# A change to a kernel

A Trainium2 kernel in raw Bass. Each change is traced through the code before it is run; then its result is given, and at the end why.

## The inputs

From the reference program:

~~~python
D_MODEL = 1024
BATCH = 1
SEQ = 256
DEPTH = 1
GRID_W = 64
CTX_LEN = 256
N_MIXERS = 4
N_MOD = 6
EPS = 1e-6
FFN_HIDDEN = -(-8 * D_MODEL // (3 * 256)) * 256
GLA_HEADS = 4
GLA_QK = D_MODEL // 2
GLA_VD = D_MODEL
GLA_DK = GLA_QK // GLA_HEADS
GLA_DV = GLA_VD // GLA_HEADS
GLA_RANK = 16
GLA_GATE_NORM = 16.0
GLA_CHUNK = 64
GLA_IN = 2 * GLA_QK + GLA_VD + D_MODEL + 2 * GLA_RANK
HY_SHORT = 3
HY_BANDS = 16
HY_EMB = 1 + 2 * HY_BANDS
HY_FILTER_DIM = 64
HY_DECAY_TARGET = 1e-2
HY_FAST_DECAY = 0.3
HY_SLOW_DECAY = 1.5
ML_HEADS = 4
ML_INNER = 2 * D_MODEL
ML_DH = ML_INNER // ML_HEADS
ML_BLOCK = 4
ML_NBLOCKS = ML_INNER // ML_BLOCK
ML_CONV = 3
ML_CHUNK = 64
S5_GROUP = 16
S5_GROUPS = D_MODEL // S5_GROUP
S5_STATE = 64
S5_DT_MIN = 1e-3
S5_DT_MAX = 1e-1
N_GLA = (DEPTH + 3) // N_MIXERS
N_HY = (DEPTH + 2) // N_MIXERS
N_ML = (DEPTH + 1) // N_MIXERS
N_S5 = DEPTH // N_MIXERS
DEPTH_2 = 2
HEAD_DIM = 64
ROPE_THETA = 10000.0
RMS_EPS = 1e-6
QBLK = 128
NEG_INF = -1e30
def setup_inputs(seed=0):
    out = dict(first_inputs(seed))
    for name, value in second_inputs(seed + 1).items():
        if name != "x":
            out[name + "_2"] = value
    return out
def setup_inputs(seed=0):
    import zlib
    import numpy as np
    out = dict(_drawn_inputs(seed))
    spreads = {}
    factors = {'gla_norm_g': 5.087, 'ev_q_norm_2': 7.09, 'ev_kv_norm_2': 3.753}
    for name, (base, spread) in spreads.items():
        noise = np.random.default_rng([zlib.crc32(name.encode()), seed]).standard_normal(out[name].shape)
        drawn = base * np.exp(spread * noise) if base else spread * noise
        out[name] = jnp.asarray(drawn.astype(out[name].dtype))
    for name, factor in factors.items():
        out[name] = (out[name] * factor).astype(out[name].dtype)
    return out
~~~

## The kernel

This version passes the check below. Parts that the changes do not touch are left out, as marked.

~~~python
from contextlib import ExitStack
import numpy as np
import concourse.bass as bass
from concourse import mybir
ACT = mybir.ActivationFunctionType
ALU = mybir.AluOpType
F32 = mybir.dt.float32
F32R = mybir.dt.float32r
BF16 = mybir.dt.bfloat16
U32 = mybir.dt.uint32
AX = mybir.AxisListType.X
P = 128
SEQ = 256
NT = SEQ // P
D = 1024
KD = D // P
EPS = 1e-6
GRID = 64
GH, GDK, GDV, RANK, CHUNK = 4, 128, 256, 16, 64
GLA_QK, GLA_V = GH * GDK, GH * GDV
GATE_NORM = 16.0
FF = 2816
FFC = FF // P
# ... lines 24 to 26 left out
NA_H, MLA_H, OD_H = 8, 8, 16
NOPE, ROPE, QR, KVR = 64, 32, 256, 128
MQ = NOPE + ROPE
DFF = 4 * D
MLP_RING = 4
MLP_LOOPS = DFF // 256 // MLP_RING
OD_PAIRS = OD_H // 2
RPB = NA_H * 15 * 31
NEG = -1e30
C_ID, C_GM, C_NM, C_MR, C_OM, C_OR, C_PM = 0, 128, 384, 896, 1024, 2048, 2304
C_ALL = 2816
VA_C, VA_CC, VA_NG, VA_MB, VA_QN, VA_KN, VA_BG, VA_N = 0, 8, 16, 48, 96, 98, 99, 107
# ... lines 39 to 80 left out
def program(nc, a, out):
    with ExitStack() as ctx:
# ... lines 83 to 86 left out
        bank = [ctx.enter_context(nc.psum_tensor(f"bank{i}", [P, 512], F32)) for i in range(8)]
# ... lines 88 to 91 left out
        def over(name, where, at, words):
            return nc.alloc_sbuf_tensor_at(name, [P, words], F32R, offset=areas[where] + 4 * at)
        pool = area("weight_pool", POOL)
        work = area("work", 21504)
        hTs = area("hT", 4096)
        res = sb("residual", [P, NT, D])
        normed = area("normed", NT * D)
        xn = normed[:, :].rearrange("p (t d) -> p t d", t=NT)
# ... lines 100 to 106 left out
        gnrow = sb("gnrow", [P, GDV])
        stat = sb("stat", [P, 192])
        zero = sb("zero", [P, 512], BF16)
# ... lines 110 to 113 left out
        skew = nc.dram_tensor("bias_copies", (GRID, RPB), F32).ap()
# ... lines 115 to 171 left out
        act_a = view(work, 16384, 2, 512)
        act_s = view(work, 19456, 2, 512)
        hT2 = [view(over(f"hT_{w}", "hT", 2048 * i, 2048), 0, KD, SEQ) for i, w in enumerate(("high", "low"))]
        mid2 = [view(over(f"hidden_{w}", "work", 17408 + 1024 * i, 1024), 0, 2, 512) for i, w in enumerate(("high", "low"))]
        ffU = [[over(f"ffn_up{j}_{w}", "work", at + 2048 * i, 2048) for i, w in enumerate(("high", "low"))]
# ... lines 177 to 187 stand in the diff
        EV_CHUNKS = ((15616, 18432), (0, 15424), (2048, 18432), (4096, 15424), (6144, 18432), (8192, 0))
        evW = [[over(f"ev_w{i}_high", "work" if i < 5 else "normed", hi, SLOT), over(f"ev_w{i}_low", "weight_pool", lo, SLOT)] for i, (lo, hi) in enumerate(EV_CHUNKS)]
# ... lines 190 to 209 left out
        raw = view(work, 6144, 2, 256)
        odT = view(work, 12800, KD, SEQ)
        frow = consts[:, C_OM:C_OM + D]
        na_mask = view(consts, C_NM, NT, SEQ)
        mrope = view(consts, C_MR, NT, 2, ROPE)
        omask = view(consts, C_OM, NT, 512)
# ... lines 216 to 229 stand in the diff
            od_ps od_raw od_v rot_ready qkT_ps qkT_out out_ready
            w_used out_used act_chain dve_chain""".split()
        s = {n: sem(n) for n in names}
# ... lines 233 to 235 left out
        def plan(key, at, parts, free, ring=None):
            e = Load()
            size = sum(int(np.prod(sh)) for _, sh, _ in parts)
            assert at + size <= POOL, key
            e.at, e.size, e.parts, e.free = at, size, parts, free
            name = ring or f"w_{key}"
            if parts[0][2] is not None:
                if name not in landed:
                    landed[name] = [sem(name), 0]
                landed[name][1] += 16 * len(parts)
                e.sem, e.value = landed[name][0], landed[name][1]
            e.after = {}
            for b in loads:
                if b.at < at + size and at < b.at + b.size:
                    e.after[b.free[0]] = max(b.free[1], e.after.get(b.free[0], 0))
            loads.append(e)
            return e
        def pv(e, i=0):
            off, sh, _ = e.parts[i]
# ... lines 255 to 257 left out
        gout = a["gla_w_out"][0].rearrange("(k p) n -> p k n", p=P)
# ... lines 259 to 264 left out
        odin = a["od_w_in_2"][0].rearrange("(k p) (g j m c) -> p k g j m c", p=P, g=3, j=3, c=P)
        odo = a["od_w_o_2"][0].rearrange("(k p) n -> p k n", p=P)
        w1v = a["mlp_w1_2"].rearrange("l (k p) (s c) -> l p k s c", p=P, c=256)
        w2v = a["mlp_w2_2"].rearrange("l (s f p) n -> l p s f n", p=P, f=2)
        L = {}
# ... lines 270 to 292 left out
        for i in (8, 9):
            for half in range(2):
                L["mod", i, half] = plan(f"mod{i}_{half}", 4096 * (i - 8) + 2048 * half,
                                         [(0, (4, 512), mod_v[:, 4 * half:4 * half + 4, i, :])], ("mod_rows", i + 1),
# ... lines 297 to 303 stand in the diff
        for f in range(FFC):
            if f == 2:
                for half in range(2):
                    L["mod", 11, half] = plan(f"mod11_{half}", 8192 + 2048 * half,
                                              [(0, (4, 512), mod_v[:, 4 * half:4 * half + 4, 11, :])], ("mod_rows", 12),
                                              ring=f"w_ring{(4, 0)[half]}")
# ... lines 310 to 317 left out
        L["uq"] = plan("ev_uq", 11264, [(0, (2, 768), uq)], ("mq_ps", 4), ring="w_ffn2")
        for i in range(2):
            L["eo", i] = plan(f"ev_out{i}", [8192, 12288][i], [(0, (4, D), evo[:, 4 * i:4 * i + 4, :])], ("out_used", 4 - i),
                              ring=f"w_ffn{i + 3}")
# ... lines 322 to 337 stand in the diff
            def __init__(self, eng, count):
                self.eng, self.count, self.base, self.k = eng, count, 0, 0
            def __call__(self, ins):
                ins.then_inc(self.count, 1)
                self.k += 1
                self.eng.wait_ge(self.count, self.base + self.k)
            def enter(self, i, per):
                self.saved, self.per = self.base + self.k, per
                self.base, self.k = self.saved + i * per, 0
            def leave(self, times):
                assert self.k == self.per, self.k
# ... lines 349 to 361 stand in the diff
        NS = 96
        U_OD = NA_H + MLA_H
        @block.sync
        def _(sp):
            def fetch(e):
                for name, value in e.after.items():
                    sp.wait_ge(s[name], value)
# ... lines 369 to 408 left out
            for t in range(NT):
                for h in range(2):
                    sp.wait_ge(s["out_ready"], 2 * t + h + 1)
                    sp.dma_start(out[0, t * P:t * P + P, 512 * h:512 * h + 512], xn[:, t, 512 * h:512 * h + 512]).then_inc(s["stored"], 16)
            sp.wait_ge(s["stored"], 16 * 2 * NT)
        @block.gpsimd
# ... lines 415 to 435 stand in the diff
                    v = rG[:, t, GDV * h:GDV * h + GDV]
                    g.tensor_tensor(v, v, gnrow[:, :], ALU.mult).then_inc(s["gr_ready"], 1)
            for k in range(6):
                g.wait_ge(s["go_hi"], k + 1)
# ... lines 440 to 446 stand in the diff
            g.wait_ge(s["w_used"], FFC)
            for t in range(NT):
                for hf in range(2):
                    r = 2 * t + hf
                    for rk in range(4):
                        src = bass.AP(skew.tensor, (rk - r + 7) * 31 + 15, [[RPB - 1, GRID], [15 * 31, NA_H], [1, GRID]])
                        g.dma_start(nabias[GRID * hf:GRID * hf + GRID, :, t, GRID * rk:GRID * rk + GRID], src)\
                         .then_inc(s["bias_loaded"], 16)
            g.wait_ge(s["bias_loaded"], 16 * 16)
# ... lines 456 to 463 stand in the diff
            for at, src in [(VA_C, a["c"]), (VA_CC, a["c_ctx"].rearrange("(o n) -> o n", o=1)), (VA_NG, a["norm_g"][0]),
                            (VA_MB, a["mod_b"]), (VA_QN, a["ev_q_norm_2"]), (VA_KN, a["ev_kv_norm_2"]),
                            (VA_BG, a["gla_b_gate"][0])]:
                o, n = src.shape
                act.dma_start(vec_rows(at, o * n // P), src.rearrange("o (r p) -> (o r) p", p=P))\
                   .then_inc(s["c_loaded" if at < VA_NG else "vecs_loaded"], 16)
# ... lines 470 to 484 left out
            def norm_stats(n, src, ready, count, before=None):
                junk = work[:, 0:D] if n < 2 else work[:, 20480:20480 + D]
# ... lines 487 to 493 left out
            def norm_evac(n, dst, gain, shift, order=by_sma, split=False):
                for b in (0, 2):
# ... lines 496 to 501 left out
                    if split:
                        for k in (2 * b, 2 * b + 1):
                            src = turned_bank(n, b)[:, 256 * (k - 2 * b):256 * (k - 2 * b) + 256]
                            ins = act.activation(by_sma(hT2[0][:, k, :]), order(src), ACT.Identity, scale=gain(k),
                                                 bias=shift(k) if shift else 0.0)
                        ins.then_inc(s["hT_hi"], 1)
# ... lines 508 to 514 stand in the diff
                    act.wait_ge(s["xT_ps"], 4 * n + i + 1)
                    for k in (2 * b, 2 * b + 1):
# ... lines 517 to 519 left out
            def high(dst, e, off, landed_at, done):
                act.wait_ge(e.sem, landed_at)
                act.activation(dst[:, :], pool[:, e.at + off:e.at + off + dst.shape[1]], ACT.Copy).then_inc(s[done], 1)
# ... lines 523 to 685 left out
            for k in range(2):
                act.activation(cT[:, k, :], bank[4][:, 256 * k:256 * k + 256], ACT.Copy,
                               scale=vecA[:, VA_QN + k:VA_QN + k + 1]).then_inc(s["cT_act"], 1)
# ... lines 689 to 714 left out
            def ev_exp(u):
# ... lines 716 to 718 left out
                for h in range(2):
                    half = slice(256 * h, 256 * h + 256)
                    src, scale = (bank[EV_SCORE[u % 4]][:, half], MQ ** -0.5) if u < MLA_H else (score[:, u % 2, half], 1.0)
# ... lines 722 to 729 left out
            for q in range(U_OD // 2 + 1):
# ... lines 731 to 733 left out
                    if q:
                        ev_turned(u - 2)
# ... lines 736 to 765 stand in the diff
                for j in range(MLP_RING):
                    step(MLP_LOOPS - 1, j, j + 2 < MLP_RING, j + 1 < MLP_RING)
            mlp(0)
# ... lines 769 to 776 stand in the diff
            act.activation(stat[:, NS + 32:NS + 34], stat[:, NS + 30:NS + 32], ACT.Sqrt, bias=eps, scale=1.0 / D).then_inc(s["std_ready"], 1)
            def od_values(m, par, g, t):
                act.wait_ge(s["od_ps"], 6 * m + (2 * g + t + 1))
# ... lines 780 to 785 left out
            def od_turned(m, par, g):
                act.wait_ge(s["qkT_ps"], 3 * m + (g + 1))
                act.activation(qkT[:, par, g, :], bank[2][:, :], ACT.Copy).then_inc(s["qkT_out"], 1)
            def od_col(par, j):
                return lambda _: rsum[:, 32 + 4 * par + j:33 + 4 * par + j]
            def od_pair(m, n, pm, pn):
                u = None if n is None else 4 * n + U_OD
                if m is not None:
# ... lines 794 to 802 stand in the diff
                if m is not None:
                    od_values(m, pm, 0, 1)
                    od_high(m, pm, 2, ("od_ps", 6 * m + 2))
# ... lines 806 to 833 left out
            act.wait_ge(s["pv_ps"], PV0 + 2 * OD_PAIRS)
            mlp_first(1)
            raw_square(6, 0, 9)
            raw_high(6, lambda k: vecB[:, VB_MLP + 8 + k:VB_MLP + 9 + k])
# ... lines 838 to 843 stand in the diff
            chain = Chain(dve, s["dve_chain"])
            dve.memset(stat[:, 90:91], EPS).then_inc(s["dve_init"], 1)
            dve.wait_ge(s["vec_ps"], 1)
            dve.tensor_copy(vecA[:, 0:VA_NG], bank[4][:, 0:VA_NG]).then_inc(s["vec_cols"], 1)
            def norm_scale(n, src, dst, before=None):
                at = NS + 6 * n
                for t in range(NT if before else 0):
                    before(t)
                for t in range(NT):
                    dve.wait_ge(s["std_ready"], STD_AT[n] + t + 1)
                    chain(dve.reciprocal(stat[:, at + 4 + t:at + 5 + t], stat[:, at + 2 + t:at + 3 + t]))
                    if n > 1 and t == 0:
                        dve.wait_ge(s["xT_ps"], 4 * n)
                    if n == 7:
                        for h in range(2):
                            half = slice(512 * h, 512 * h + 512)
                            dve.scalar_tensor_tensor(out=dst[:, t, half], in0=src[:, t, half], scalar=stat[:, at + 4 + t:at + 5 + t],
                                                     in1=frow[:, half], op0=ALU.mult, op1=ALU.mult).then_inc(s["out_ready"], 1)
                    else:
                        dve.tensor_scalar(dst[:, t, :], src[:, t, :], stat[:, at + 4 + t:at + 5 + t], None, ALU.mult)\
                           .then_inc(s["xn_ready"], 1)
            def norm_evac(n, dst, gain, shift, order=by_sma, split=False):
                for b in (1, 3):
                    dve.wait_ge(s["xT_ps"], 4 * n + b + 1)
                    for high in ((False, True) if split else (False,)):
                        for k in (2 * b, 2 * b + 1):
                            src, to = turned_bank(n, b)[:, 256 * (k - 2 * b):256 * (k - 2 * b) + 256], hT2[0][:, k, :] if high else dst(k)
# ... lines 871 to 882 left out
            def low(dst, whole, high, done):
                dve.tensor_tensor(dst, whole, high.bitcast(F32), ALU.subtract).then_inc(s[done], 1)
            def low_weights(pair, e, off, hi, count, done):
                dve.wait_ge(s[hi], count)
                low(pair[1][:, :], pool[:, e.at + off:e.at + off + pair[1].shape[1]], pair[0][:, :], done)
# ... lines 888 to 893 left out
                dve.tensor_tensor(cols, cols, bias, ALU.add).then_inc(s["mod_cols"], 1)
# ... lines 895 to 899 left out
            dve.tensor_copy(vecA[:, VA_NG:VA_N], bank[6][:, 0:VA_N - VA_NG]).then_inc(s["vec_cols"], 1)
            dve.wait_ge(s["vec_ps"], 3)
            dve.tensor_copy(vecB[:, :], bank[7][:, 0:VB_N]).then_inc(s["vec_cols"], 1)
# ... lines 903 to 1102 left out
            def split_hidden(j, n, product):
                whole, hi, lo = act_s[:, j % 2, 0:n], mid2[0][:, j % 2, 0:n], mid2[1][:, j % 2, 0:n]
                chain(dve.tensor_tensor(whole, *product, ALU.mult))
                chain(dve.tensor_copy(hi, whole))
                low(lo, whole, hi, "ff_mid")
# ... lines 1108 to 1150 left out
            dve.tensor_copy(rrow, bank[3][:, 0:256]).then_inc(s["row_out"], 1)
# ... lines 1152 to 1157 left out
                dve.tensor_tensor(a0, src, cos, ALU.mult).then_inc(s["dve_chain"], 1)
# ... lines 1159 to 1211 left out
            def neg_max(u, j, src, halves, scale, addend):
                dve.wait_ge(s["s_ps"], u + 1)
                v = bank[3 + j % 2][:, :].rearrange("p (a k) -> p a k", a=halves)
                dst = stat[:, 48 + 2 * (j % 4):48 + 2 * (j % 4) + halves]
# ... lines 1216 to 1224 left out
            def ev_max(u):
                dve.wait_ge(s["s_ps"], u + 1)
                v = bank[EV_SCORE[u % 4]][:, :].rearrange("p (a k) -> p a k", a=2)
                dst = stat[:, 48 + 2 * (u % 4):50 + 2 * (u % 4)]
# ... lines 1229 to 1246 left out
                dve.tensor_copy(oT[:, (p + 4) % 8, :], bank[EV_OUT[p % 2]][:, 0:SEQ]).then_inc(s["o_out"], 1)
# ... lines 1248 to 1258 left out
            def inverse_mean(n):
                at = NS + 6 * n
                dve.wait_ge(s["mean_ready"], 2 * (n - 3) + 2)
# ... lines 1262 to 1301 stand in the diff
                for j in range(MLP_RING):
                    step(MLP_LOOPS - 1, j, j + 2 < MLP_RING, j + 1 < MLP_RING)
            mlp(0)
            def od_low(m, par, g):
# ... lines 1306 to 1312 stand in the diff
            def od_rotate(m, par, g, t):
                dve.wait_ge(s["od_raw"], 6 * m + (2 * g + t + 1))
# ... lines 1315 to 1328 left out
            def od_out(n):
                dve.wait_ge(s["pv_ps"], 2 * n + (PV0 + 2))
                dve.tensor_copy(dilated(odT[:, n, :]), by_sma(bank[7][:, 0:SEQ])).then_inc(s["o_out"], 1)
# ... lines 1332 to 1366 left out
            for t in range(NT):
                update(4, t)
# ... lines 1369 to 1376 stand in the diff
            def landed_wait(e):
                pe.wait_ge(e.sem, e.value)
            pe.wait_ge(s["c_loaded"], 16 * 2)
            pe.wait_ge(s["consts_loaded"], 16)
            pe.transpose(bank[4][:, 0:VA_NG], hTs[0:VA_NG, 0:P], ident[0:VA_NG, 0:VA_NG]).then_inc(s["vec_ps"], 1)
# ... lines 1382 to 1392 left out
            def turn_raw(n, order=None):
                for t in range(NT):
                    pe.wait_ge(s["res_ready"], 2 * (n - 2) + t + 1)
                    for b in RAW_ORDER:
                        for k in (2 * b, 2 * b + 1):
                            to = turned_bank(n, b)[:, 256 * (k - 2 * b):256 * (k - 2 * b) + 256]
# ... lines 1399 to 1580 left out
            def split_mm(out_, left, right, start, stop, running=False):
                flag = {"skip_group_check": True} if running or not (start or stop) else {}
                mm(out_, left[0], right[0], start=start, stop=False, **flag)
                mm(out_, left[0], right[1], start=False, stop=False, **flag)
                return mm(out_, left[1], right[0], start=False, stop=stop, **flag)
            def both(pair, pick):
                return [pick(x) for x in pair]
# ... lines 1588 to 1604 left out
            for b in range(4):
                for k in range(4, KD):
                    ins = out_part(k, b)
                if b == 1:
                    ins.then_inc(s["y_half"], 1)
            ins.then_inc(s["out_used"], 1)
            mod_slice(10)
            mod_slice(11)
            mod_turn(10)
# ... lines 1614 to 1621 stand in the diff
                pe.wait_ge(s["loU_ready"], f + 1)
                if not isinstance(f, int) or f >= 2:
                    pe.wait_ge(s["ff_mid"], f - 1)
# ... lines 1625 to 1815 left out
            pe.wait_ge(s["o_out"], 7)
            ev_out(1, 4, 4).then_inc(s["out_used"], 1)
# ... lines 1818 to 1855 stand in the diff
            def od_proj(m, par, g, t):
                if t == 0:
# ... lines 1858 to 1866 left out
                ins.then_inc(s["od_ps"], 1)
            def od_place():
                pe.wait_ge(s["root_ready"], 2)
                for tile in range(NT):
# ... lines 1871 to 1877 stand in the diff
                    pe.wait_ge(s["qkT_out"], 3 * m + g)
                for j in range(2):
# ... lines 1880 to 1908 left out
            def od_out(t, k0, kn):
# ... lines 1910 to 1986 left out
def kernel(**inputs):
# ... lines 1988 to 1999 left out
    args["consts"] = nc.dram_tensor("in_consts_dram", table.shape, F32, kind="ExternalInput").ap()
# ... lines 2001 to 2004 left out
~~~

## The check

Each version is built for the chip and then run in the instruction-level simulator with its race detector on. The run must end, and the outputs must be finite and agree with the reference within bounds. A version can fail by a data race, a semaphore race, a deadlock, NaN or inf, wrong values, a read of memory that it has not written, or a refusal by the build. The simulator fills memory that was never written with NaN and refuses most reads of bytes that still belong to an earlier tile. The race detector takes semaphore waits and drains, with what follows from them, as order. Queue order serves between TensorE's matmuls and transposes, except in the row-tile case below; on another engine it does not order a compute instruction's write after an earlier compute instruction's read, whatever the distance. It also counts as data races, when nothing orders them, two engines on one PSUM bank and 32-partition quadrant, reads included; two matmuls from different row tiles of one tiling mode into one bank and quadrant; and two Pool instructions in which different Q7 cores both read or both write the same 16 partitions, the cores being counted from each operand's start partition. A wait on an engine's compute instruction covers its earlier compute instructions. Most reads of SBUF or PSUM bytes last written under another tensor's name are refused, padding included.

## Change 1, to the kernel above

~~~diff
--- before.py
+++ after.py
@@ -177,11 +177,20 @@
                for j, at in enumerate((0, 10240))]
         ffD = [[over(f"ffn_down{j}_{w}", "work", at + 4096 + 1024 * i, 1024) for i, w in enumerate(("high", "low"))]
                for j, at in enumerate((0, 10240))]
-        mlU = [[over(f"mlp_up{j}_{w}", "work", 8192 * j + 2048 * i, 2048) for i, w in enumerate(("high", "low"))] for j in range(2)]
-        mlD = [[over(f"mlp_down{j}_{w}", "work", 8192 * j + 4096 + 2048 * i, 2048) for i, w in enumerate(("high", "low"))]
-               for j in range(2)]
+        upH = [over(f"mlp_up{j}_high", "work", 2048 * j, 2048) for j in range(2)]
+        upL = [over(f"mlp_up_slot{j}_low", "weight_pool", 4096 * j, 2048) for j in range(MLP_RING)]
+        DOWN_AT = (4096, 15104)
+        downH = [over(f"mlp_down{j}_high", "work", at, 1536) for j, at in enumerate(DOWN_AT)]
+        downL = [over(f"mlp_down_slot{j}_low", "weight_pool", 4096 * j + 2560, 1536) for j in range(MLP_RING)]
+        mixedH = [over(f"mlp_sums{j}_high", "work", at + 1536, 2048) for j, at in enumerate(DOWN_AT)]
+        mixedL = [over(f"mlp_sums{j}_low", "work", at + 3584, 2048) for j, at in enumerate(DOWN_AT)]
+        mixed = [work[:, at + 3584:at + 5632] for at in DOWN_AT]
+        sqr2 = [[over(f"squares{j}_{w}", "work", at + 896 * i, 896) for j, at in enumerate((9728, 12800))] for i, w in enumerate(("high", "low"))]
+        squares = work[:, 11520:12544]
+        positive = work[:, 14592:15104]
+        ends = [work[:, at:at + 512] for at in (4096, 4608, 5120, 5632, 0, 512)]
         odW = [[over(f"od_w{j}_{w}", where, at + 3072 * i, 3072) for i, w in enumerate(("high", "low"))]
-               for j, (where, at) in enumerate((("weight_pool", 9216), ("work", 6656)))]
+               for j, (where, at) in enumerate((("weight_pool", 0), ("work", 6656)))]
         evC = [[over(f"ev_c{i}_{w}", where, at + step * i, 1664) for w, where, at, step in (("high", "work", 8192, 2048), ("low", "weight_pool", 12288, 1664))]
                for i in range(2)]
         QK_BANK = (6, 7, 2, 3, 6, 7, 6, 7)
@@ -216,14 +225,14 @@
         orope = view(consts, C_OR, NT, 2, HD)
         place = view(consts, C_PM, NT, SEQ)
         gmask = consts[:, C_GM:C_GM + 2 * P].bitcast(U32).rearrange("p (z i) -> p z i", z=2)
-        names = """c_loaded vecs_loaded consts_loaded x_loaded ctx_loaded small_loaded gain_loaded gate_w_loaded table_copied bias_loaded final_loaded stored
-            pool_zeroed zero_ready silc_zeroed dve_init vec_ps vec_cols silu_done mod_rows mod_loaded mod_copied mod_turned mod_cols eff_ready
-            std_ready mean_ready root_ready row_ps row_out ev_hi ev_lo place_ps place_ready xn_ready xT_ps hT_act hT_dve
+        names = """c_loaded vecs_loaded consts_loaded x_loaded ctx_loaded small_loaded gate_w_loaded tables_copied bias_loaded stored
+            pool_zeroed silc_zeroed dve_init vec_ps vec_cols silu_done mod_rows mod_loaded mod_copied mod_turned mod_cols eff_ready
+            std_ready mean_ready root_ready row_ps row_out ev_hi ev_lo xn_ready xT_ps hT_act hT_dve
             glr_ps glr_ready gate_ps gate_in gate_ln gate_sum exp_b decay_ready d_ready exp_d kd_ready ke_ready
             gla_hT_hi gla_hT_lo gla_hi gla_lo half_used proj_ps proj_out silu_r gr_ready keT_ps keT_act keT_dve sT_ps sT_ready upd_ps state_ready inter_ps o_ps o_sq o_sum o_std og_ready
             go_hi go_lo go_lo_dve ogT_ps ogT_hi ogT_lo rows_out rows_in y_half y_square y_gated y_std res_ready
             hiU_ready loU_ready hiD_ready loD_ready od_hi od_lo hT_hi hT_lo
-            ff_ps ff_act ff_mid
+            ff_ps ff_act ff_mid sums_ready squares_whole squares_high seven_ps seven_out seven_sum seven_rest
             c_ps c_std c_ready cT_ps cT_act cT_dve kpe_ready qk_ps qk_dve vn_ps vn_act vn_dve
             mk_ps mk_out mv_ps mv_out mq_ps mq_rot mqT_ps mqT_out bias_ready
             s_ps max_ready prob_ready prob_scaled pT_ps pT_ready pv_ps o_out
@@ -297,7 +306,7 @@
                                          ring=f"w_ring{2 * (i - 8) + half}")
         plan("gla_split", 10240, [(0, (8192,), None)], ("proj_ps", 20))
         for i in range(2):
-            L["go", i] = plan(f"gla_out{i}", [8192, 12288][i], [(0, (4, D), gout[:, 4 * i:4 * i + 4, :])], ("out_used", i + 1))
+            L["go", i] = plan(f"gla_out{i}", [8192, 12288][i], [(0, (4, D), gout[:, 4 * i:4 * i + 4, :])], ("out_used", i + 1), ring=f"w_mlp{i}")
         plan("gla_out_high", 16384, [(0, (2048,), None)], ("out_used", 2))
         FB = 3072
         L["ffn"] = []
@@ -322,16 +331,16 @@
         def plan_mlp(l):
             L["mlp", l] = []
             for st in range(MLP_RING * MLP_LOOPS):
-                L["mlp", l].append(plan(f"mlp{l}_{st}", 4096 * ((st + 2 * l) % MLP_RING),
+                L["mlp", l].append(plan(f"mlp{l}_{st}", 4096 * (st % MLP_RING),
                                         [(0, (KD, 256), w1v[l][:, :, st, :]), (2048, (2, D), w2v[l][:, st, :, :])],
-                                        ("loD_ready", FFC + 16 * l + st + 1),
+                                        ("w_used", FFC + 16 * l + st + 1),
                                         ring=f"w_mlp{st % MLP_RING}"))
         plan_mlp(0)
-        L["od"] = [plan(f"od{g}", 3072 * g, [(1024 * j, (KD, P), odin[:, :, g, j, m, :]) for j in range(3)],
+        L["od"] = [plan(f"od{g}", 6144 + 3072 * g, [(1024 * j, (KD, P), odin[:, :, g, j, m, :]) for j in range(3)],
                         ("od_lo", 3 * m + g + 1), ring=f"w_od{g}") for m in range(OD_PAIRS) for g in range(3)]
-        plan("od_split", 9216, [(0, (6144,), None)], ("od_ps", 6 * OD_PAIRS))
+        plan("od_split", 0, [(0, (6144,), None)], ("od_ps", 6 * OD_PAIRS))
         for i in range(2):
-            L["oo", i] = plan(f"od_out{i}", [0, 4096][i], [(0, (4, D), odo[:, 4 * i:4 * i + 4, :])], ("out_used", i + 5),
+            L["oo", i] = plan(f"od_out{i}", [8192, 12288][i], [(0, (4, D), odo[:, 4 * i:4 * i + 4, :])], ("out_used", i + 5),
                               ring=f"w_ring{i}")
         plan_mlp(1)
         class Chain:
@@ -349,13 +358,16 @@
                 self.base, self.k = self.saved + times * self.per, 0
         EV_SCORE, EV_OUT, PV0 = (0, 1, 3, 4), (2, 7), NA_H
         def turned_bank(n, b):
-            return bank[4 * n + b] if n < 2 else bank[(5, 4, 7, 6)[b]]
+            return bank[4 * n + b] if n < 2 else bank[{4: (6, 7, 4, 5), 5: (1, 0, 3, 2), 6: (6, 7, 4, 5)}.get(n, (5, 4, 7, 6))[b]]
         K_ORDER = (2, 3, 0, 1, 6, 7, 4, 5)
         RAW_ORDER = (1, 0, 3, 2)
         RAW_HI = {3: 2, 4: 6, 5: 10, 6: 14}
         STD_AT = {0: 0, 1: 2, 2: 4, 7: 8}
         def y_done(n):
-            return (s["w_used"], FFC + 16 * (n // 2)) if n % 2 else (s["out_used"], n + 2)
+            return (s["w_used"], FFC) if n == 1 else (s["out_used"], n + 2)
+        SEVEN = (("down", 0, 0), ("mixed", 2, 5), ("mixed", 1, 3), ("mixed", 3, 1), ("mixed", 0, 4), ("down", 2, 2), ("down", 1, 6))
+        def seven_scale(n, t):
+            return stat[:, 96 + 6 * (n + 1) + 4 + t:96 + 6 * (n + 1) + 5 + t]
         def lat_chunk(z, j):
             return j if z == 0 else 3 - j
         block = ctx.enter_context(nc.Block())
@@ -415,21 +427,21 @@
         def _(g):
             g.memset(silc[:, :, :], 0.0).then_inc(s["silc_zeroed"], 1)
             g.memset(wgate, 0.0).then_inc(s["pool_zeroed"], 1)
-            g.memset(zero[:, :], 0.0).then_inc(s["zero_ready"], 1)
+            g.memset(zero[:, :], 0.0).then_inc(s["pool_zeroed"], 1)
             g.wait_ge(s["pool_zeroed"], 1)
             for z in range(2):
                 for copy in range(4):
                     lo = 2 * RANK * copy + RANK * z
                     g.dma_start(wgate[lo:lo + RANK, GLA_QK * z:GLA_QK * z + GLA_QK], a["gla_w_gate"][0, z])\
                      .then_inc(s["gate_w_loaded"], 16)
-            g.dma_start(gnrow[:, :], a["gla_norm_g"][0].partition_broadcast(P)).then_inc(s["gain_loaded"], 16)
-            g.dma_start(skew, a["ev_rpb_2"].rearrange("o h r c -> o (h r c)").to_broadcast([GRID, RPB])).then_inc(s["table_copied"], 16)
+            g.dma_start(gnrow[:, :], a["gla_norm_g"][0].partition_broadcast(P)).then_inc(s["tables_copied"], 16)
+            g.dma_start(skew, a["ev_rpb_2"].rearrange("o h r c -> o (h r c)").to_broadcast([GRID, RPB])).then_inc(s["tables_copied"], 16)
             def gate_rows(n):
                 g.wait_ge(s["eff_ready"], 3 + 2 * n)
                 g.dma_start(gates[n].rearrange("(k p) -> p k", p=P), eff[:, 3 + n, :], allow_slow_non_contiguous=True).then_inc(s["rows_out"], 16)
                 g.wait_ge(s["rows_out"], 16 * n + 16)
                 g.dma_start(rows[:, n, :], gates[n].partition_broadcast(P)).then_inc(s["rows_in"], 16)
-            g.wait_ge(s["gain_loaded"], 16)
+            g.wait_ge(s["tables_copied"], 32)
             g.wait_ge(s["silu_r"], 4)
             for t in range(NT):
                 for h in range(GH):
@@ -440,7 +452,6 @@
                 e = L["go", k // 4]
                 g.tensor_tensor(goL[k][:, :], pool[:, e.at + D * (k % 4):e.at + D * (k % 4) + D], goH[k][:, :].bitcast(F32), ALU.subtract)\
                  .then_inc(s["go_lo"], 1)
-            g.wait_ge(s["table_copied"], 16)
             g.wait_ge(s["o_ps"], 1)
             gate_rows(0)
             gate_rows(1)
@@ -456,8 +467,39 @@
             g.wait_ge(s["consts_loaded"], 32)
             for h in range(NA_H):
                 g.tensor_tensor(nabias[:, h], nabias[:, h], na_mask, ALU.add).then_inc(s["bias_ready"], 1)
+            def mlp_sums(l, r, j):
+                e, per = L["mlp", l][j % MLP_RING], 16 * 2
+                raw, dst = pool[:, e.at + 2048:e.at + 4096], mixed[j % 2]
+                g.wait_ge(e.sem, r * per + (e.value + per * (j // MLP_RING)))
+                g.tensor_tensor(dst[:, 0:1024].rearrange("p (a c) -> p a c", a=2), raw[:, 0:512].unsqueeze(1).to_broadcast([P, 2, 512]),
+                                raw[:, 512:1536].rearrange("p (a c) -> p a c", a=2), ALU.subtract).then_inc(s["sums_ready"], 1)
+                g.wait_ge(s["sums_ready"], r * 16 + (64 * l + 4 * j + 1))
+                g.tensor_tensor(dst[:, 1024:1536], dst[:, 512:1024], raw[:, 512:1024], ALU.subtract).then_inc(s["sums_ready"], 1)
+                g.wait_ge(s["sums_ready"], r * 16 + (64 * l + 4 * j + 2))
+                g.tensor_tensor(dst[:, 1536:2048], dst[:, 1024:1536], raw[:, 1536:2048], ALU.add).then_inc(s["sums_ready"], 1)
+                g.wait_ge(s["sums_ready"], r * 16 + (64 * l + 4 * j + 3))
+                g.wait_ge(s["hiD_ready"], r * 8 + (FFC + 32 * l + 2 * j + 1))
+                g.tensor_tensor(downL[j % MLP_RING][:, :], raw[:, 512:2048], downH[j % 2][:, :].bitcast(F32), ALU.subtract).then_inc(s["sums_ready"], 1)
+            def mlp(l):
+                mlp_sums(l, 0, 0)
+                with g.Fori(0, MLP_LOOPS - 1) as i:
+                    for j in range(MLP_RING):
+                        g.wait_ge(s["w_used"], i * MLP_RING + (FFC + 16 * l + j))
+                        mlp_sums(l, i, j + 1)
+                for j in range(MLP_RING - 1):
+                    g.wait_ge(s["w_used"], (MLP_LOOPS - 1) * MLP_RING + (FFC + 16 * l + j))
+                    mlp_sums(l, MLP_LOOPS - 1, j + 1)
+                n, right = 3 + 2 * l, [res[:, 1, 0:512], res[:, 1, 512:1024]]
+                for i, (h, op) in enumerate(((1, ALU.add), (0, ALU.add), (0, ALU.subtract))):
+                    g.wait_ge(s["seven_out"], 4 * l + i + 2)
+                    if i == 2:
+                        g.wait_ge(s["seven_rest"], 3 * l + 2)
+                    g.tensor_tensor(right[h], right[h], ends[3 + i], op).then_inc(s["seven_rest"], 1)
+            g.wait_ge(s["o_out"], 8)
+            mlp(0)
             g.wait_ge(s["o_out"], 8 + OD_PAIRS)
-            g.dma_start(frow, a["norm_final_2"].partition_broadcast(P)).then_inc(s["final_loaded"], 16)
+            g.dma_start(frow, a["norm_final_2"].partition_broadcast(P)).then_inc(s["bias_loaded"], 16)
+            mlp(1)
         @block.scalar
         def _(act):
             chain = Chain(act, s["act_chain"])
@@ -508,7 +550,8 @@
             def raw_square(n, t, count):
                 act.wait_ge(s["res_ready"], count)
                 at = NS + 6 * n + t
-                act.activation(work[:, 20480:20480 + D], res[:, t, :], ACT.Square, accum_out=stat[:, at:at + 1]).then_inc(s["mean_ready"], 1)
+                junk = work[:, 20480:20480 + D] if n == 3 else xn[:, 0, :]
+                act.activation(junk, res[:, t, :], ACT.Square, accum_out=stat[:, at:at + 1]).then_inc(s["mean_ready"], 1)
                 act.wait_ge(s["mean_ready"], 2 * (n - 3) + t + 1)
             def raw_high(n, gain):
                 for i, b in enumerate(RAW_ORDER):
@@ -736,30 +779,52 @@
                 if q == 0:
                     act.wait_ge(s["vn_ps"], 2)
                     act.activation(vN[:, 1, :], bank[7][:, :], ACT.Copy, scale=stat[:, NS + 23:NS + 24]).then_inc(s["vn_act"], 1)
+            def mlp_high(l, r, j):
+                e, per = L["mlp", l][j % MLP_RING], 16 * 2
+                return e, r * per + (e.value + per * (j // MLP_RING))
+            def down_high(l, r, j):
+                e, landed_at = mlp_high(l, r, j)
+                high(downH[j % 2], e, 2560, landed_at, "hiD_ready")
+            def up_high(l, r, j):
+                e, landed_at = mlp_high(l, r, j)
+                high(upH[j % 2], e, 0, landed_at, "hiU_ready")
+            def mixed_high(l, r, j):
+                act.wait_ge(s["sums_ready"], r * 16 + (64 * l + 4 * j + 3))
+                act.activation(mixedH[j % 2][:, :], mixed[j % 2], ACT.Copy).then_inc(s["hiD_ready"], 1)
             def mlp_first(l):
-                e = L["mlp", l]
-                high(mlU[0][0], e[0], 0, e[0].value, "hiU_ready")
-                high(mlD[0][0], e[0], 2048, e[0].value, "hiD_ready")
-                high(mlU[1][0], e[1], 0, e[1].value, "hiU_ready")
+                up_high(l, 0, 0)
+                down_high(l, 0, 0)
+                up_high(l, 0, 1)
+                mixed_high(l, 0, 0)
+            def seven_out(l):
+                scale = seven_scale(3 + 2 * l, 1)
+                act.wait_ge(s["seven_ps"], 6 * l + 1)
+                act.activation(ends[0], bank[0][:, :], ACT.Copy).then_inc(s["seven_out"], 1)
+                act.activation(ends[3], bank[0][:, :], ACT.Copy, scale=scale).then_inc(s["seven_out"], 1)
+                act.wait_ge(s["seven_sum"], l + 1)
+                act.activation(ends[4], ends[1], ACT.Copy, scale=scale).then_inc(s["seven_out"], 1)
+                act.wait_ge(s["seven_ps"], 6 * l + 5)
+                act.activation(ends[5], bank[4][:, :], ACT.Copy, scale=scale).then_inc(s["seven_out"], 1)
             act.wait_ge(s["o_out"], 8)
             mlp_first(0)
             raw_square(4, 0, 5)
             raw_high(4, lambda k: vecB[:, VB_MLP + k:VB_MLP + k + 1])
             raw_square(4, 1, 6)
             def mlp(l):
-                first, per = L["mlp", l], 16 * 2
                 def step(r, j, n_up, n_down):
                     st = r * MLP_RING + (FFC + 16 * l + j)
                     act.wait_ge(s["ff_ps"], st + 1)
-                    act.wait_ge(s["ff_mid"], st - 1)
-                    act.activation(act_a[:, j % 2, :], bank[4 + j % 2][:, :], ACT.Relu).then_inc(s["ff_act"], 1)
-                    if n_up:
-                        e = first[(j + 2) % MLP_RING]
-                        high(mlU[j % 2][0], e, 0, r * per + (e.value + per * ((j + 2) // MLP_RING)), "hiU_ready")
+                    act.activation(positive, bank[7][:, :], ACT.Relu).then_inc(s["ff_act"], 1)
+                    act.wait_ge(s["squares_whole"], r * MLP_RING + (16 * l + j + 1))
+                    act.wait_ge(s["w_used"], st - 1)
+                    act.activation(sqr2[0][j % 2][:, :], squares[:, P:1024], ACT.Copy).then_inc(s["squares_high"], 1)
                     if n_down:
                         act.wait_ge(s["w_used"], st)
-                        e = first[(j + 1) % MLP_RING]
-                        high(mlD[(j + 1) % 2][0], e, 2048, r * per + (e.value + per * ((j + 1) // MLP_RING)), "hiD_ready")
+                        down_high(l, r, j + 1)
+                    if n_up:
+                        up_high(l, r, j + 2)
+                    if n_down:
+                        mixed_high(l, r, j + 1)
                 with act.Fori(0, MLP_LOOPS - 1) as i:
                     for j in range(MLP_RING):
                         step(i, j, True, True)
@@ -769,8 +834,9 @@
             def od_high(m, par, g, free):
                 act.wait_ge(s[free[0]], free[1])
                 high(odW[(3 * par + g) % 2][0], L["od"][g], 0, 48 * m + 48, "od_hi")
-            od_high(0, 0, 0, ("loD_ready", FFC + 16))
+            od_high(0, 0, 0, ("w_used", FFC + 14))
             act.activation(stat[:, 92:93], eps, ACT.Sqrt)
+            seven_out(0)
             raw_square(5, 0, 7)
             raw_high(5, lambda k: vecB[:, VB_MIX + 8 + k:VB_MIX + 9 + k])
             raw_square(5, 1, 8)
@@ -794,9 +860,9 @@
                     od_high(m, pm, 1, ("w_used", FFC + 16) if isinstance(m, int) and m == 0 else ("od_ps", 6 * m))
                     if n is None:
                         act.activation(stat[:, 92:93], eps, ACT.Exp)
-                        act.wait_ge(s["place_ps"], 1)
-                        act.activation(stat[:, 93:95], bank[3][:, 0:2], ACT.Copy).then_inc(s["place_ready"], 1)
-                        act.wait_ge(s["place_ready"], 1)
+                        act.wait_ge(s["row_ps"], 2)
+                        act.activation(stat[:, 93:95], bank[3][:, 0:2], ACT.Copy).then_inc(s["row_out"], 1)
+                        act.wait_ge(s["row_out"], 2)
                     od_values(m, pm, 0, 0)
                 if n is not None:
                     od_turned(n, pn, 2)
@@ -838,6 +904,7 @@
             raw_square(6, 1, 10)
             mlp(1)
             act.activation(stat[:, 92:93], eps, ACT.Sqrt)
+            seven_out(1)
             norm_stats(7, res, s["res_ready"], 12)
         @block.vector
         def _(dve):
@@ -1262,40 +1329,78 @@
                 chain(dve.tensor_scalar(stat[:, at + 2:at + 4], stat[:, at:at + 2], 1.0 / D, EPS, ALU.mult, ALU.add))
                 chain(dve.reciprocal(stat[:, at + 4:at + 6], stat[:, at + 2:at + 4]))
             def update(n, t):
-                dve.wait_ge(*((s["y_half"], n + 1) if t == 0 else y_done(n)))
+                dve.wait_ge(*((s["y_half"], 2 + n // 2) if t == 0 else y_done(n)))
                 for h in range(2):
                     v = res[:, t, 512 * h:512 * h + 512]
-                    if n % 2:
-                        at = NS + 6 * (n + 1) + 4 + t
-                        ins = dve.scalar_tensor_tensor(out=v, in0=bank[2 * t + h][:, :], scalar=stat[:, at:at + 1], in1=v,
-                                                       op0=ALU.mult, op1=ALU.add)
-                    else:
-                        ins = dve.tensor_tensor(v, v, bank[2 * t + h][:, :], ALU.add)
+                    ins = dve.tensor_tensor(v, v, bank[2 * t + h][:, :], ALU.add)
                 ins.then_inc(s["res_ready"], 1)
                 dve.wait_ge(s["res_ready"], 2 * n + t + 1)
+            def seven_update(l, t):
+                n = 3 + 2 * l
+                left, right = res[:, t, 0:512], res[:, t, 512:1024]
+                def add(to, part):
+                    return dve.scalar_tensor_tensor(out=to, in0=part, scalar=seven_scale(n, t), in1=to, op0=ALU.mult, op1=ALU.add)
+                def landed_product(i):
+                    dve.wait_ge(*((s["seven_ps"], 6 * l + i) if i < 7 else (s["w_used"], FFC + 16 * l + 16)))
+                if t == 0:
+                    dve.wait_ge(s["seven_out"], 4 * l + 1)
+                    landed_product(2)
+                    dve.tensor_tensor(ends[1], bank[1][:, :], ends[0], ALU.add).then_inc(s["seven_sum"], 1)
+                    dve.wait_ge(s["seven_sum"], l + 1)
+                    landed_product(3)
+                    chain(dve.tensor_tensor(ends[2], bank[2][:, :], ends[1], ALU.subtract))
+                    add(right, ends[2]).then_inc(s["dve_chain"], 1)
+                    add(left, ends[2]).then_inc(s["dve_chain"], 1)
+                    chain.k += 2
+                    landed_product(4)
+                    dve.wait_ge(s["dve_chain"], chain.base + chain.k - 1)
+                    add(right, bank[3][:, :])
+                    dve.wait_ge(s["seven_out"], 4 * l + 4)
+                    dve.wait_ge(s["dve_chain"], chain.base + chain.k)
+                    ins = add(left, bank[4][:, :])
+                else:
+                    landed_product(6)
+                    dve.wait_ge(s["seven_rest"], 3 * l + 3)
+                    add(right, bank[5][:, :])
+                    landed_product(7)
+                    ins = add(left, bank[6][:, :])
+                ins.then_inc(s["res_ready"], 1)
+                dve.wait_ge(s["res_ready"], 2 * n + t + 1)
+            def up_low(l, r, j):
+                e = L["mlp", l][j % MLP_RING]
+                dve.wait_ge(s["hiU_ready"], r * MLP_RING + (FFC + 16 * l + j + 1))
+                low(upL[j % MLP_RING][:, :], pool[:, e.at:e.at + 2048], upH[j % 2][:, :], "loU_ready")
+            def mixed_low(l, r, j):
+                dve.wait_ge(s["hiD_ready"], r * 8 + (FFC + 32 * l + 2 * j + 2))
+                low(mixedL[j % 2][:, :], mixed[j % 2], mixedH[j % 2][:, :], "loD_ready")
             def mlp_first(l):
-                e, n = L["mlp", l], FFC + 16 * l
-                low_weights(mlU[0], e[0], 0, "hiU_ready", n + 1, "loU_ready")
-                low_weights(mlD[0], e[0], 2048, "hiD_ready", n + 1, "loD_ready")
-                low_weights(mlU[1], e[1], 0, "hiU_ready", n + 2, "loU_ready")
+                up_low(l, 0, 0)
+                up_low(l, 0, 1)
+                mixed_low(l, 0, 0)
             mlp_first(0)
             for t in range(NT):
                 update(2, t)
             raw_low(4, lambda k: vecB[:, VB_MLP + k:VB_MLP + k + 1])
             inverse_mean(4)
             def mlp(l):
-                first = L["mlp", l]
                 def step(r, j, n_up, n_down):
                     st = r * MLP_RING + (FFC + 16 * l + j)
                     dve.wait_ge(s["ff_act"], st + 1)
-                    dve.wait_ge(s["w_used"], st - 1)
-                    split_hidden(j, 512, (act_a[:, j % 2, :], act_a[:, j % 2, :]))
+                    dve.wait_ge(s["ff_mid"], st)
+                    chain(dve.tensor_tensor(squares[:, 0:512], positive, positive, ALU.mult))
+                    chain(dve.tensor_tensor(squares[:, 512:768].rearrange("p (a c) -> p a c", a=2), squares[:, 128:384].rearrange("p (a c) -> p a c", a=2),
+                                            squares[:, 0:128].unsqueeze(1).to_broadcast([P, 2, P]), ALU.add))
+                    chain(dve.tensor_tensor(squares[:, 768:896], squares[:, 640:768], squares[:, 128:256], ALU.add))
+                    dve.tensor_tensor(squares[:, 896:1024], squares[:, 768:896], squares[:, 384:512], ALU.add).then_inc(s["squares_whole"], 1)
+                    dve.wait_ge(s["squares_whole"], r * MLP_RING + (16 * l + j + 1))
+                    dve.wait_ge(s["squares_high"], r * MLP_RING + (16 * l + j + 1))
+                    low(sqr2[1][j % 2][:, :], squares[:, P:1024], sqr2[0][j % 2][:, :], "ff_mid")
                     if n_up:
-                        low_weights(mlU[j % 2], first[(j + 2) % MLP_RING], 0, "hiU_ready", st + 3, "loU_ready")
+                        up_low(l, r, j + 2)
                     if n_down:
-                        low_weights(mlD[(j + 1) % 2], first[(j + 1) % MLP_RING], 2048, "hiD_ready", st + 2, "loD_ready")
+                        mixed_low(l, r, j + 1)
                 with dve.Fori(0, MLP_LOOPS - 1) as i:
-                    chain.enter(i, 2 * MLP_RING)
+                    chain.enter(i, 3 * MLP_RING)
                     for j in range(MLP_RING):
                         step(i, j, True, True)
                 chain.leave(MLP_LOOPS - 1)
@@ -1306,7 +1411,7 @@
                 low_weights(odW[(3 * par + g) % 2], L["od"][g], 0, "od_hi", 3 * m + (g + 1), "od_lo")
             od_low(0, 0, 0)
             for t in range(NT):
-                update(3, t)
+                seven_update(0, t)
             raw_low(5, lambda k: vecB[:, VB_MIX + 8 + k:VB_MIX + 9 + k])
             dve.wait_ge(s["std_ready"], 8)
             dve.reciprocal(stat[:, NS + 34:NS + 36], stat[:, NS + 32:NS + 34]).then_inc(s["root_ready"], 1)
@@ -1369,8 +1474,8 @@
             raw_low(6, lambda k: vecB[:, VB_MLP + 8 + k:VB_MLP + 9 + k])
             inverse_mean(6)
             mlp(1)
-            dve.wait_ge(s["final_loaded"], 16)
-            norm_scale(7, res, xn, before=lambda t: update(5, t))
+            dve.wait_ge(s["bias_loaded"], 16 * 17)
+            norm_scale(7, res, xn, before=lambda t: seven_update(1, t))
         @block.tensor
         def _(pe):
             mm = pe.matmul
@@ -1614,8 +1719,8 @@
             mod_turn(11)
             pe.wait_ge(s["mod_cols"], 12)
             turn_tokens(2, xn)
-            def zero_banks():
-                for b in range(4):
+            def zero_banks(which=range(4)):
+                for b in which:
                     mm(bank[b][:, :], zero[:, 0:P], zero[:, :], start=True, stop=False, skip_group_check=True)
             zero_banks()
             def ffn_up(f, j):
@@ -1818,38 +1923,39 @@
             ev_out(0, 2, 2).then_inc(s["y_half"], 1)
             ev_out(1, 0, 4).then_inc(s["out_used"], 1)
             def mlp(l):
-                def up(st, j):
-                    pe.wait_ge(s["loU_ready"], st + 1)
-                    pe.wait_ge(s["ff_mid"], st - 1)
+                def up(r, j):
+                    pe.wait_ge(s["loU_ready"], r * MLP_RING + (FFC + 16 * l + j + 1))
+                    pe.wait_ge(s["ff_act"], r * MLP_RING + (FFC + 16 * l + j))
                     for f in range(2):
                         for n, k in enumerate(K_ORDER):
                             if n % 2 == 0 and f == 0:
                                 pe.wait_ge(s["hT_lo"], 8 + 8 * l + n // 2 + 1)
-                            ins = split_mm(bank[4 + j % 2][:, 256 * f:256 * f + 256],
-                                           both(mlU[j % 2], lambda x: x[:, 256 * k + P * f:256 * k + P * f + P]),
+                            ins = split_mm(bank[7][:, 256 * f:256 * f + 256],
+                                           both((upH[j % 2], upL[j % MLP_RING]), lambda x: x[:, 256 * k + P * f:256 * k + P * f + P]),
                                            both(hT2, lambda x: x[:, k, :]), n == 0, n == KD - 1)
                     ins.then_inc(s["ff_ps"], 1)
-                def down(st, j, last=False):
-                    pe.wait_ge(s["ff_mid"], st + 1)
-                    pe.wait_ge(s["loD_ready"], st + 1)
-                    for t in range(NT):
-                        for f, b in ((0, 2 * t), (0, 2 * t + 1), (1, 2 * t), (1, 2 * t + 1)):
-                            at = D * f + 512 * (b % 2)
-                            ins = split_mm(bank[b][:, :], both(mid2, lambda x: x[:, j % 2, 256 * f + P * (b // 2):256 * f + P * (b // 2) + P]),
-                                           both(mlD[j % 2], lambda x: x[:, at:at + 512]), False, last and f == 1, running=True)
-                        if last and t == 0:
-                            ins.then_inc(s["y_half"], 1)
+                def down(r, j, last=False):
+                    pe.wait_ge(s["ff_mid"], r * MLP_RING + (FFC + 16 * l + j + 1))
+                    pe.wait_ge(s["loD_ready"], r * MLP_RING + (FFC + 16 * l + j + 1))
+                    pe.wait_ge(s["sums_ready"], r * 16 + (64 * l + 4 * j + 4))
+                    halves = {"down": (downH[j % 2], downL[j % MLP_RING]), "mixed": (mixedH[j % 2], mixedL[j % 2])}
+                    for b, (which, i, left) in enumerate(SEVEN):
+                        ins = split_mm(bank[b][:, :], both((sqr2[0][j % 2], sqr2[1][j % 2]), lambda x: x[:, P * left:P * left + P]),
+                                       both(halves[which], lambda x: x[:, 512 * i:512 * i + 512]), False, last, running=True)
+                        if last and b < 6:
+                            ins.then_inc(s["seven_ps"], 1)
                     ins.then_inc(s["w_used"], 1)
                 zero_banks()
-                def round_of(st, last=False):
+                up(0, 0)
+                zero_banks((4, 5, 6))
+                with pe.Fori(0, MLP_LOOPS - 1) as i:
                     for j in range(MLP_RING):
-                        up(st + j, j)
-                        if j:
-                            down(st + (j - 1), j - 1)
-                    down(st + (MLP_RING - 1), MLP_RING - 1, last)
-                with pe.Fori(0, MLP_LOOPS - 1) as i:
-                    round_of(i * MLP_RING + (FFC + 16 * l))
-                round_of((MLP_LOOPS - 1) * MLP_RING + (FFC + 16 * l), last=True)
+                        up(i, j + 1)
+                        down(i, j)
+                for j in range(MLP_RING):
+                    if j + 1 < MLP_RING:
+                        up(MLP_LOOPS - 1, j + 1)
+                    down(MLP_LOOPS - 1, j, j == MLP_RING - 1)
             turn_raw(4)
             mlp(0)
             turn_raw(5, lambda v: v.rearrange("p (s m a) -> p a m s", s=4, m=4))
@@ -1871,7 +1977,7 @@
                     for t in range(NT):
                         ins = mm(bank[3][:, tile:tile + 1], place[:, t, P * tile:P * tile + P], stat[:, NS + 34 + t:NS + 35 + t],
                                  start=(t == 0), stop=(t == 1))
-                ins.then_inc(s["place_ps"], 1)
+                ins.then_inc(s["row_ps"], 1)
             def od_turn(m, par, g):
                 pe.wait_ge(s["rot_ready"], 6 * m + (2 * g + 2))
                 if not isinstance(m, int) or m or g:
~~~

### Trace

1. Hunks in order.
   - Buffers: upH, downH, mixedH, sqr2, squares, positive and ends in work. upL and downL lie inside the weight_pool slots. odW[0] moves to pool 0.
   - Names: zero_ready, gain_loaded, table_copied, final_loaded, place_ps and place_ready merge into others. The sums_*, squares_* and seven_* names are new.
   - Plans: gla_out rings are renamed, mlp slots are freed by w_used, and od and od_out move.
   - turned_bank, y_done, SEVEN and seven_scale change.
   - Pool: mlp_sums and the tail sums. ACT: step, seven_out, junk in xn, row_ps and row_out. DVE: update, seven_update, step. PE: up on bank 7, seven products on banks 0-6.

2. Algebra. Bank 7 gives blocks t0f0=A11, t1f0=A21, t0f1=A12, t1f1=A22. `squares[:, P:1024]` gives lefts 0..6 = A21, A12, A22, A11+A21, A11+A12, A11+A12+A21 and the sum of all. mixed 0..3 = B11-B12, B11-B21, B11-B21-B12, and that plus B22. down 0..2 = B12, B21, B22. SEVEN then gives P0=A21·B12, P1=(A11+A12+A21)(B11-B12-B21), P2=(A11+A21)(B11-B21), P3=A12·mixed3, P4=(A11+A12)(B11-B12), P5=A22·B22, P6=all·B21.

3. Reassembly. U=P0+P1, and ends[2]=P2-U = A11B12-A12B11+A12B12+A12B21. Adding P3 leaves A11B12+A12B22, the t0 right half. Adding P4 leaves A11B11+A12B21, the t0 left half. For t1, right is P0+P5 and left is U-P4+P6 = A21B11+A22B21. Pool's ops add, add, subtract on ends[3], ends[4], ends[5] match, so the values are right.

4. Work layout: upH 0-4096, downH0 4096-5632, mixedH0 5632-7680, mixed0 7680-9728, sqr2 9728-11520, squares 11520-12544, sqr2 12800-14592, positive 14592-15104, downH1 15104-16640, mixedH1 16640-18688, mixed1 18688-20736. None overlap. The sets written before the first ff_ps are 0-9728 and mixed1. odT, 12800-14848, meets only buffers written after ff_ps, hence after PE has read odT.

5. Does Pool write mixed1 too early? For chunk 1 it waits `w_used` FFC+16l, after o_out 8 (12 in the second layer). Where oT lies is in left-out lines. Printed users of 18688-20736 before the MLP include ev_w highs, act_s, mid2's low half and the old junk, whose phases precede o_out 8. Nothing printed conflicts.

6. Pool counts. Chunk c ends sums_ready at 64l+4c+4, and r*16 matches four chunks of four. hiD_ready has two per chunk, down_high at FFC+32l+2c+1 and mixed_high one later. mlp_first issues up, down, up, mixed, as counted. Chunk c+1 waits w_used FFC+16l+c, meaning down(c-1) is finished, which last read that mixed half. Middle trip c=5: the wait is FFC+16l+5 and sets chunk 6 loose after down(4). Last c=14 releases chunk 15 at base+14.

7. In-place pool halves. downL is at 4096j+2560 = raw[512:2048]. Pool waits for its own third sum and for hiD_ready before overwriting, so ACT's read of the raw words is over. upL overwrites raw 0-2048 after hiU_ready. Reads of raw are under the pool name that the DMA wrote, and PE reads under upL and downL. Refill waits w_used st+1, which follows from loU, loD and sums waits, covering all readers. e.value includes gla_out's 16 on the shared ring.

8. Hidden chunk c. PE up(c) waits ff_act base+c, so bank 7 is drained. ACT overwrites positive only after squares_whole of c-1. DVE overwrites squares after squares_high of c-1. ACT writes sqr2 after w_used base+c-1, so down(c-2) is done. Each is closed. upH is refilled in step c after ff_ps c+1.

9. Deadlock? PE runs up(c+1), then down(c). up(c+1) needs step c's relu and up_low from step c-1. down(c) needs ff_mid from step c and mixed_low(c) from step c-1. ACT's down_high(c+1) needs only down(c-1). No cycle. `chain.enter(i, 3 * MLP_RING)` matches three chained calls per step.

10. PSUM start. zero_banks on 0-3 follows turn_raw's res_ready waits. up(0,0) writes bank 7 first, and turned_bank(4,1) is bank 7, whose block K_ORDER consumes first after hT_lo 9. All four hT_lo waits precede zeroing 4-6. n=6 repeats this. For n=5, turn_raw uses banks 0-3 after res_ready 7. By then DVE has read 1-4, and its seven_out wait covers ACT's bank 0 reads. Banks 5 and 6 stay for t=1. The banks of od_proj are left out.

11. Tail. seven_ps rises once per bank 0-5, and bank 6 is covered by w_used base+16. DVE reads bank 4 only after seven_out 4l+4, so ACT and DVE do not share it. Pool's writes to res t=1 wait seven_out; its two left writes are ordered by seven_rest 3l+2, and DVE waits 3l+3. `add(right, bank[3][:, :])` waits base+k-1, the first add. ends overlie even-chunk or up buffers, finished once chunk 15's first product has landed.

12. Does `2 + n // 2` break update(0)? It would demand 2 there. Printed calls are n=2 (3) and n=4 (4), which fit y_half after GLA, FFN, EV and OD, as MLP no longer increments it. Calls for 0 and 1 are not printed, and the ungated form does not suit those row-gated blocks.

13. Merged semaphores. tables_copied is waited at its full 32. bias_loaded's 17th DMA is issued after 256 was waited. pool_zeroed rises twice from one engine. row_out's second increment follows row_ps 2, itself behind root_ready 2 from DVE, after DVE's first row_out increment. Pool touches no PSUM.

14. OD. odW[0] at 0-6144 covers slots 0 and 1, last used by chunks 12 and 13, and `w_used` FFC+14 closes that. od_split frees mlp slots 0 and 1 by od_ps 24. odW[1] in work starts at 6656, above ends[3] at 6144.

15. Junk in xn[:, 0, :] overwrites the normed area. Its printed earlier users, ev_w5 and the reads of `turn_tokens(2, xn)`, are finished by o_out 8, and the two squares are ordered by mean_ready.

16. Weighed: no fault is found in printed lines. The riskiest new access is Pool's in-place downL, closed by its hiD_ready wait. Remaining doubt lies in left-out buffer places (oT) and od banks. The forecast is a pass.

Verdict before the run: it passes the check (chance of passing: 77 in 100).

### Result

The version passed the check. It also gave the right result on a Trainium2 chip.

## Why change 1 passed

A near version failed with a data race:

~~~text
PsumBankConflict: PSUM bank conflict (core 0): DVE READ(bank4) and the earlier Activation READ(bank4) both use PSUM bank 4, partitions 0-31, and nothing orders them: the earlier instruction is Activation instruction #383 and engine DVE is only synchronized with Activation instructions through #380.
Prior Instruction I-1981 : ACT Activation wait:S[seven_ps]>=5 out=[dt.float32@work_set+512:[[21504, 128], [1, 512]]] in=[dt.float32@bank4_set:[[512, 128], [1, 512]], 0, dt.float32@stat_set+125:[[192, 128], [1, 1]], 0] func=ActivationFunctionType.Copy  update:S[seven_out]++1
[cut]
~~~

From that version to this one:

~~~diff
--- before.py
+++ after.py
@@ -1356,5 +1356,5 @@
                     dve.wait_ge(s["dve_chain"], chain.base + chain.k - 1)
                     add(right, bank[3][:, :])
-                    landed_product(5)
+                    dve.wait_ge(s["seven_out"], 4 * l + 4)
                     dve.wait_ge(s["dve_chain"], chain.base + chain.k)
                     ins = add(left, bank[4][:, :])
~~~

The easiest place to break is bank 4 in the tail. ACT copies it with `act.activation(ends[5], bank[4][:, :], ACT.Copy, scale=scale)` while DVE adds it with `ins = add(left, bank[4][:, :])`. Both become possible on one PE event, the fifth `seven_ps` increment of the layer.

In the near version DVE waited `landed_product(5)`, that is `seven_ps` 6l+5, the count ACT also waits for. That ordered each read after the matmul but not the two reads against each other. The message names this pair: an ACT read of bank 4 with `wait:S[seven_ps]>=5`, writing `work_set+512`, which is `ends[5]`. DVE was synchronized only through ACT #380 and the copy is #383; #380 is likely the `ends[0]` copy, awaited as `seven_out` 4l+1.

Here DVE waits `dve.wait_ge(s["seven_out"], 4 * l + 4)`. ACT raises `seven_out` four times per layer, the fourth on the bank 4 copy, so that read has finished. ACT's own `seven_ps` wait carries the matmul order along.

The rule is in the check and the message; the Trainium skill's PSUM page agrees that two engines collide on one bank and quadrant even when both only read. The version also ran right on a chip; the near version on a chip is not run.

The trace in hindsight. Step 11 decided it: "DVE reads bank 4 only after seven_out 4l+4" closes the place where the near version failed, although step 16 ranked Pool's in-place `downL` as the riskiest access.

Four false phrases, none affecting the result. Step 9, "down_high(c+1) needs only down(c-1)": `high` also waits `e.sem` for the load, and on ACT's queue step c's `ff_ps` and `squares_whole` waits stand before it. Step 14, "ends[3] at 6144": the list starts it at 5632; 6144 is its end, still below 6656. Step 5, "12 in the second layer", and step 14, "od_ps 24", both take `OD_PAIRS` as 4: `OD_PAIRS = OD_H // 2` with `OD_H` 16 is 8, so Pool waits `o_out` 16 there and `od_split` is freed at `od_ps` 48.

Steps 5, 10, 12 and 15 lean partly on left-out lines: oT's place, the banks of `od_proj`, the first two updates, and earlier users of the normed area. The pass settles these doubts for the simulator's run, and the chip's right result adds to that without proving each one.

To carry over. When a change lets a second engine read a PSUM bank that another engine also reads, check that one reader waits on the other's completion; a shared wait on the matmul orders neither read against the other.
